# A change to a kernel

A Trainium2 kernel in raw Bass. Each change is traced through the code before it is run; then its result is given, and at the end why.

## The inputs

From the reference program:

~~~python
D_MODEL = 1024
BATCH = 1
SEQ = 256
DEPTH = 2
EPS = 1e-5
HEAD_DIM = 64
SSD_HEADS = 8
SSD_WIDTH = SSD_HEADS * HEAD_DIM
SSD_GROUPS = 2
SSD_STATE = 128
SSD_CHUNK = 128
CONV_K = 4
XBC_WIDTH = SSD_WIDTH + 2 * SSD_GROUPS * SSD_STATE
MOBA_HEADS = 4
MOBA_WIDTH = MOBA_HEADS * HEAD_DIM
MOBA_BLOCK = 256
MOBA_TOPK = 3
MOBA_QBLOCK = 64
SWA_HEADS = 4
SWA_KV_HEADS = 2
SWA_WIDTH = SWA_HEADS * HEAD_DIM
SWA_KV_WIDTH = SWA_KV_HEADS * HEAD_DIM
SWA_WINDOW = 128
SWA_BLOCK = 128
MIX_WIDTH = SSD_WIDTH + MOBA_WIDTH + SWA_WIDTH
N_IN = SSD_WIDTH + XBC_WIDTH + SSD_HEADS + 3 * MOBA_WIDTH + SWA_WIDTH + 2 * SWA_KV_WIDTH
PEER_HEADS = 8
PEER_TOPK = 16
PEER_NKEYS = 128
PEER_EXPERTS = PEER_NKEYS * PEER_NKEYS
PEER_DKEY = 256
PEER_HALF = PEER_DKEY // 2
PEER_CHUNK = 128
NSA_HEADS = 8
NSA_HEAD_DIM = 64
NSA_KV_HEADS = 2
NSA_GROUP = NSA_HEADS // NSA_KV_HEADS
NSA_WIDTH = NSA_HEADS * NSA_HEAD_DIM
KV_WIDTH = NSA_KV_HEADS * NSA_HEAD_DIM
CMP_LEN = 32
CMP_STRIDE = 16
def setup_inputs(seed=0):
    out = dict(first_inputs(seed))
    for name, value in second_inputs(seed + 1).items():
        if name != "x":
            out[name + "_2"] = value
    return out
def setup_inputs(seed=0):
    import zlib
    import numpy as np
    out = dict(_drawn_inputs(seed))
    spreads = {}
    factors = {'norm2_g': 2.884,
     'conv_b': 4.935,
     'ssd_norm_g': 3.953,
     'moba_norm_g': 4.514,
     'swa_sinks': 3.444,
     'swa_norm_g': 4.372,
     'ffn1_pre_g_2': 2.911,
     'ffn1_post_g_2': 3.714,
     'nsa_out_g_2': 3.427,
     'ret_gn_g_2': 6.096,
     'mix_post_g_2': 3.098,
     'xa_pre_g_2': 3.483,
     'xa_post_g_2': 3.343,
     'ffn2_pre_g_2': 5.3,
     'ffn2_post_g_2': 7.359}
    for name, (base, spread) in spreads.items():
        noise = np.random.default_rng([zlib.crc32(name.encode()), seed]).standard_normal(out[name].shape)
        drawn = base * np.exp(spread * noise) if base else spread * noise
        out[name] = __import__('jax').numpy.asarray(drawn.astype(out[name].dtype))
    for name, factor in factors.items():
        out[name] = (out[name] * factor).astype(out[name].dtype)
    return out
~~~

## The kernel

This version passes the check below. Parts that the changes do not touch are left out, as marked.

~~~python
from contextlib import ExitStack
import concourse.bass as bass
import numpy as np
from concourse import mybir
F32 = mybir.dt.float32
F32R = mybir.dt.float32r
BF16 = mybir.dt.bfloat16
U32 = mybir.dt.uint32
ALU = mybir.AluOpType
ACT = mybir.ActivationFunctionType
AX = mybir.AxisListType
P = 128
DEPTH = 2
D = 1024
T = 256
TT = T // P
KC = D // P
NBLK = 512
TILE = KC * NBLK
RING = 4
ADA_DVE = 6
PART = TILE // 2
# ... lines 23 to 28 left out
PH, PK, NKEYS = 8, 16, 128
PROWS = 3
PCOLS = PROWS * PK + 4 * (PK - PROWS)
TURNS = NKEYS // 4
GROUPS = T // 8
CHOOSE = 10
LEAD = 2 * CHOOSE + 1
# ... lines 36 to 45 stand in the diff
FC = D_FF // P
NSA_H, NSA_G = 8, 2
NCMP = (T - 32) // 16 + 1
JP = 16
NORMS_1 = (2 * DEPTH - 1) * TT
RH = 4
XH = 4
C_ID, C_STRICT, C_KEEP, C_CAUS, C_BAND, C_IOTA, C_END = np.cumsum([0, 128, 128, 384, 256, 384, 128]).tolist()
# ... lines 54 to 63 left out
        self.tile_base = tiles_before
# ... lines 65 to 69 left out
        self.tiles = {}
        self.parts = {}
        self.last_part = {}
    def fill(self, name, n, bank=None, times=1, parts=0, of=None, last=None, start=0):
# ... lines 74 to 91 left out
def plan_first(before=None):
# ... lines 93 to 106 left out
    def late(*tiles):
        for j in tiles if not before else ():
            p.fill("late", 1, start=j)
# ... lines 110 to 130 left out
    p.fill("sO", 1)
# ... lines 132 to 141 stand in the diff
    p.fill("U", 1, bank=0, times=TURNS, parts=1)
    p.fill("U", 1, bank=1, times=TURNS, parts=1, start=1)
    if before:
        p.fill("Ux0", 1, bank=1, times=TURNS - AHEAD, parts=1)
    for n, (layer, t, u) in enumerate(expert_order()):
        if before and layer == 0 and u == 1 and t >= AHEAD:
            p.fill("Ux1", 1, bank=3 - t, parts=1, start=t)
# ... lines 149 to 158 stand in the diff
    p.fill_base = [c + b for c, b in zip(before.fill_count, before.fill_base)]
# ... lines 160 to 216 left out
class At:
    def __init__(self, plan, l, banks_filled, banks_emptied, tiles_landed, tiles_used, ps, ring, part):
        self.plan, self.l, self.part = plan, l, part
        self.bf, self.be, self.tl, self.tu = banks_filled, banks_emptied, tiles_landed, tiles_used
        self.ps, self.ring = ps, ring
    def bank(self, name, i=0):
        return self.ps[:, self.plan.fills[name, i][0], :]
# ... lines 224 to 229 left out
    def filled(self, name, i=0, it=0):
# ... lines 231 to 233 left out
        return self.bf[b], self.l * self.plan.fill_count[b] + it + (self.plan.fill_base[b] + n + 1)
    def emptied(self, name, i=0, it=0):
        b, n = self._use(name, i, it)
        return self.be[b], n + 2
    def fill_sem(self, name, i=0):
# ... lines 239 to 261 stand in the diff
    def __init__(self, turn, n, sems):
# ... lines 263 to 269 left out
    def upper_free(self):
        return self.sems["upper_used"], self._count(0)
# ... lines 272 to 275 left out
    def lower_free(self):
        return self.sems["parts_done"], self._count(0)
    def lower(self):
        return self.sems["lower_ready"], self._count(RAW)
    def done(self):
        return self.sems["parts_done"], self._count(SPLIT)
# ... lines 282 to 287 left out
def two_mixers_and_peer_then_nsa_retention_memory(nc, a, out, gates_dram, mem_dram, ada_dram):
    firsts = [plan_first()]
# ... lines 290 to 292 left out
    with ctx:
        def sb(name, n, dt=F32):
            return ctx.enter_context(nc.sbuf_tensor(name, [P, n], dt))
        def sem(name):
            return ctx.enter_context(nc.semaphore(name))
        ring_at = -(-nc.sbuf_base // 32) * 32
        ring = ctx.enter_context(nc.sbuf_tensor("weights", [P, RING, TILE], F32))
        work_at = -(-nc.sbuf_base // 32) * 32
        work = sb("work", 16384)
        scr_at = -(-nc.sbuf_base // 32) * 32
        scr = sb("scr", 6144)
        mod_at = -(-nc.sbuf_base // 32) * 32
        mod = sb("mod", 6 * D)
# ... lines 306 to 311 left out
        cst = sb("cst", C_END)
# ... lines 313 to 322 left out
        upper_ready, upper_used = sem("upper_ready"), sem("upper_used")
        lower_ready, parts_done = sem("lower_ready"), sem("parts_done")
# ... lines 325 to 332 left out
        def S(name):
            if name not in signals:
                signals[name] = sem(name)
            return signals[name]
        def expert_part(l, it, n):
            return Part(it + (firsts[l].turn_base + firsts[l].turns - TURNS), n, piece_sems)
        def part(plan, l, name, i, after=0):
            return Part(l * plan.turns + plan.turn_base, plan.parts[name, i] + after, piece_sems)
# ... lines 341 to 348 left out
        zeros = caus[:, P:2 * P]
        iota = cst[:, C_IOTA:C_IOTA + P]
        def view(buf, at_, n, pat=None, **kw):
            v = buf[:, at_:at_ + n]
            return v.rearrange(pat, **kw) if pat else v
# ... lines 354 to 365 left out
        xs = view(scr, 0, 1024, "p (a n) -> p a n", a=TT)
        xdt = view(scr, 1024, 1024, "p (a n) -> p a n", a=TT)
        Aseg = view(scr, 2048, 768, "p (b n) -> p b n", b=2)
        tmpA = view(work, 0, 1024, "p (b n) -> p b n", b=2)
        tmpX = view(scr, 2048, 2048, "p (a n) -> p a n", a=TT)
# ... lines 371 to 382 stand in the diff
        cand = view(work, 8192, 16 * PCOLS, "p (g n) -> p g n", g=16)
# ... lines 384 to 386 left out
        V16 = view(scr, 0, 512, "p (g k) -> p g k", g=32)
# ... lines 388 to 411 left out
        lower = parts_at("weights_lower", [P, 2, PART], ring_at + 4 * 3 * TILE)
# ... lines 413 to 417 left out
        hid_up = parts_at("hidden_upper", [P, 2, 2, T], h_at)
        hid_lo = parts_at("hidden_lower", [P, 2, 2, T], h_at + 4 * 4 * T)
# ... lines 420 to 466 left out
        EPS1_COL, EPS2_COL = st[:, 320:321], st[:, 321:322]
# ... lines 468 to 475 left out
        def _(sp):
# ... lines 477 to 479 left out
            def load_raw(plan, l, src):
                for (name, i), n in plan.parts.items():
                    e = part(plan, l, name, i)
# ... lines 483 to 485 left out
            k = at(firsts[0], 0)
# ... lines 487 to 493 stand in the diff
            def load_late(s):
                if s >= LATE_BUFS:
                    sp.wait_ge(S("late_used"), s - LATE_BUFS + 1)
                sp.dma_start(late_sub(s), a["ada_l"][s]).then_inc(late_landed[s % LATE_BUFS], 16)
# ... lines 498 to 502 left out
            sp.sem_inc(S("held"), 1)
            for l in range(DEPTH):
# ... lines 505 to 531 left out
                        sp.dma_start(ada_bias_row[0:1, :], a["ada_b"][1:2, tile * NBLK:(tile + 1) * NBLK])\
# ... lines 533 to 536 left out
                def keep_row(tile):
                    sp.wait_ge(*k.emptied("row", tile))
# ... lines 539 to 541 left out
                for n, (layer, t, u) in enumerate(expert_order()):
                    e = expert_part(l, 0, n)
# ... lines 544 to 550 stand in the diff
                            if ada_sub_step(s) + 4 == n:
# ... lines 552 to 565 left out
            sp.wait_ge(S("col_in"), 16 * (1 + DEPTH))
            sp.wait_ge(S("rows_in"), 32 * (DEPTH + 1))
            sp.wait_ge(S("second_done"), DEPTH + 1)
# ... lines 569 to 571 left out
        def _(g):
            for b in range(8):
                g.sem_inc(banks_emptied[b], 1)
            for s in range(RING):
                g.sem_inc(tiles_used[s], 1)
            g.sem_inc(S("first_done"), 1)
            g.sem_inc(S("second_done"), 1)
            g.sem_inc(lower_ready, RAW)
            g.sem_inc(upper_used, SPLIT)
# ... lines 581 to 587 stand in the diff
                g.wait_ge(*part(firsts[l], 0, "wq", 7).lower())
# ... lines 589 to 595 left out
        def _(pe):
# ... lines 597 to 606 left out
                    pe.sem_inc(S("held"), 1)
# ... lines 608 to 616 left out
            def scaled_transposes(k, name, value, busy=0, src=x, signal="diag"):
                if busy:
                    keep_busy(k, name, busy)
                for t in range(TT):
                    pe.wait_ge(S(signal), value + (t + 1))
                    pe.sem_inc(S("held"), 1)
                    for i in range(4):
                        if t == 0:
                            pe.wait_ge(*k.free(name, i))
                        for e in range(2):
                            c = 2 * i + e
                            m = mm(k.bank(name, i)[:, (2 * e + t) * P:(2 * e + t + 1) * P],
                                   src[:, t, c * P:(c + 1) * P], diag[:, t, :], start=True, stop=True,
                                   skip_group_check=True)
# ... lines 631 to 706 left out
                pe.sem_inc(S("held"), 1)
# ... lines 708 to 794 left out
            for l in range(DEPTH):
                k = at(firsts[l], 0)
                def late_sum(*tiles):
                    for j in tiles if l == 0 else ():
                        s = KC * j + KC
                        pe.wait_ge(S("late_used"), s)
                        pe.wait_ge(*k.free("late", j))
                        mm(k.bank("late", j), ones, late_acc[j], start=True, stop=True)\
                            .then_inc(k.fill_sem("late", j), 1)
# ... lines 804 to 812 left out
                        pe.sem_inc(S("held"), 1)
# ... lines 814 to 891 left out
                for i in range(ATT_H):
                    pe.wait_ge(*k.emptied("sPT", i))
# ... lines 894 to 897 left out
                m.then_inc(k.fill_sem("sO"), 1)
# ... lines 899 to 905 left out
                pe.drain().then_inc(k.fill_sem("y", 0), 1)
                pe.drain().then_inc(k.fill_sem("y", 1), 1)
                for i in range(4):
# ... lines 909 to 914 stand in the diff
                    parts_by_feature(k, 0, "wq", i, src=hT1, fresh=(k, "h2T", "upper1", l * 12 + 8))
                for i in range(8):
                    pe.wait_ge(*k.emptied("wq", i))
                for i in range(8):
                    t, hp = i // 4, i % 4
                    pe.wait_ge(*k.free("s", i))
                    for j in range(4):
                        c = 4 * hp + j
                        key = colp[:, K1["k1" if j % 2 == 0 else "k2"]:][:, 0:P]
# ... lines 924 to 930 stand in the diff
                        by_feature(expert_part(l, 0, n), k.bank("U", u), hT1)
# ... lines 932 to 935 left out
                def ada_rows(n):
                    for tile in range(ADA_TILES if l + 1 < DEPTH else 0):
                        if ada_sub_step(KC * tile + KC - 1) + 2 == n:
                            pe.wait_ge(*k.free("row", tile))
                            pe.wait_ge(S("ada_used"), KC * tile + KC)
                            mm(k.bank("row", tile)[0:1, :], ones[:, 0:1], ada_acc[tile % 2], start=True, stop=True,
                               skip_group_check=True).then_inc(k.fill_sem("row", tile), 1)
# ... lines 943 to 946 left out
                for i in range(2):
# ... lines 948 to 951 left out
                    m.then_inc(k.fill_sem("eT", i), 1)
                def gate_group(i):
                    pe.wait_ge(S("hot"), l * GROUPS + (i + 1))
                    for j in range(2):
# ... lines 956 to 959 left out
                        m.then_inc(k.fill_sem("G", j), 1)
# ... lines 961 to 965 left out
# ... lines 966 to 971 stand in the diff
                    def one_pass(src, w):
                        for c in range(2):
                            for t_ in range(TT):
                                for dh in range(2):
                                    m = mm(k.bank("acc", 2 * t_ + dh), src[:, u, c, t_ * P:(t_ + 1) * P],
                                           w[:, c, dh * NBLK:(dh + 1) * NBLK], start=False, stop=False,
                                           skip_group_check=True)
# ... lines 979 to 984 stand in the diff
                    one_pass(hid_up, lo).then_inc(parts_done, 1)
                for n in range(2 * AHEAD, EXPERTS):
# ... lines 987 to 995 stand in the diff
# ... lines 996 to 998 left out
                    for nb in range(2):
                        parts_by_token(k, l, f + "d", 6 * nb, 2 * nb, tiles=6, chunks=FC, src=hid2,
# ... lines 1001 to 1072 left out
                pe.sem_inc(S("held"), 1)
# ... lines 1074 to 1135 left out
                pe.sem_inc(S("held"), 1)
                for i in range(4):
                    pe.wait_ge(*k.emptied("xv", i))
                pe.sem_inc(S("held"), 1)
# ... lines 1140 to 1142 left out
                    pe.sem_inc(S("held"), 1)
# ... lines 1144 to 1156 left out
                for i in range(XH):
                    pe.wait_ge(*k.emptied("xPT", i))
                    pe.wait_ge(*k.free("xO", i))
                    for e in range(2):
                        for c in range(2):
                            v0 = i * 2 * P + e * P
                            m = mm(k.bank("xO", i)[:, e * T:(e + 1) * T], vx[:, c, v0:v0 + P],
                                   PTx[:, i, c * T:(c + 1) * T], start=(c == 0), stop=(c == 1),
                                   skip_group_check=True)
# ... lines 1166 to 1170 left out
        def _(act):
# ... lines 1172 to 1175 left out
            def square_sum(src, junk, col):
                f(junk, src, ACT.Square, scale=float(D) ** -0.5, accum_out=SS[:, col:col + 1])\
                    .then_inc(S("square"), 1)
            def sqrt_table():
                f(stat(322, 1), EPS1_COL, ACT.Sqrt)
            def deviation(n, src, bias, scale=1.0):
                act.drain()
                f(RR[:, n:n + 1], SS[:, src:src + 1], ACT.Sqrt, bias=bias, scale=scale).then_inc(S("deviation"), 1)
# ... lines 1184 to 1199 left out
            def parts_ahead(plan, l, name, first_, n):
                for i in range(first_, first_ + n):
                    if plan.parts[name, i] + SPLIT < len(plan.parts):
                        upper_part(part(plan, l, name, i, after=SPLIT))
            def upper_tokens(k, name, signal, banks=range(4), to=hT_up):
                for i in banks:
                    act.wait_ge(*k.filled(name, i))
                    f(to[:, 2 * i:2 * i + 2, :].rearrange("p c t -> p (c t)"), k.bank(name, i), ACT.Copy)\
# ... lines 1208 to 1214 stand in the diff
            f(cT, craw, ACT.Silu).then_inc(S("cond"), 1)
# ... lines 1216 to 1234 left out
            for l in range(DEPTH):
# ... lines 1236 to 1246 left out
                def late_take(*tiles):
                    for j in tiles if l == 0 else ():
                        c = ADA_BACK[j]
                        take(k, "late", j, mod[:, c * NBLK:(c + 1) * NBLK])
# ... lines 1251 to 1254 left out
                def ahead(name, first_, n=1):
                    parts_ahead(firsts[l], 0, name, first_, n)
# ... lines 1257 to 1314 left out
                upper_tokens(k, "yT", "upper1", (2, 3))
# ... lines 1316 to 1322 stand in the diff
                    deviation(t, t, EPS1_COL)
# ... lines 1324 to 1327 left out
                for n in range(SPLIT):
# ... lines 1329 to 1335 stand in the diff
                        act.wait_ge(S("gated"), l * (2 * TURNS) + (2 * (t - AHEAD) + 2))
# ... lines 1337 to 1358 left out
                    act.sem_inc(S("held"), 1)
# ... lines 1360 to 1400 left out
                if l + 1 < DEPTH:
                    for t in range(TT):
                        act.wait_ge(S("x_peer"), l * TT + (t + 1))
                        square_sum(x[:, t, :], tmpX[:, t, :], t)
                        deviation(t, t, EPS1_COL)
                    act.wait_ge(S("first_done"), l + 2)
# ... lines 1407 to 1427 stand in the diff
                k = at(second, l)
                def upper_gains(name, g0):
                    for i in range(4):
                        act.wait_ge(*k.filled(name, i))
                        act.sem_inc(S("held"), 1)
                        for c in (2 * i, 2 * i + 1):
                            m = f(hT2[0][:, c, :], k.bank(name, i)[:, (c % 2) * T:(c % 2 + 1) * T], ACT.Copy,
                                  scale=colp[:, g0 + c:g0 + c + 1])
# ... lines 1436 to 1445 stand in the diff
                        act.sem_inc(S("held"), 1)
                        m = f(dst[:, 2 * i + e, :], k.bank(name, 2 * i + e)[:, 0:T], ACT.Copy, **kw)
                    m.then_inc(S(signal), 1)
                def after(n, name, i, factor):
                    if i == 2:
                        act.wait_ge(S("first_half"), (l * 4 + (n + 1)) * TT)
                        act.sem_inc(S("held"), 1)
# ... lines 1453 to 1455 left out
                        act.wait_ge(*k.filled(name, i))
# ... lines 1457 to 1464 stand in the diff
                act.sem_inc(S("held"), 1)
                def ffn(name, n):
                    upper_gains(name + "T", K2[name])
                    if name == "f1":
                        upper_part(part(second, l, "f1gu", 1))
                    else:
                        for i in range(4):
                            act.wait_ge(*k.emptied("f2T", i))
# ... lines 1473 to 1475 left out
                    for i in range(0, FC, 2):
                        j = i // 2
                        past = n // 3 * (FC // 2) + j
                        def first_halves(dst, part_):
                            for e in range(2):
                                act.wait_ge(*k.filled(name + "gu", 2 * part_ + e))
                                act.sem_inc(S("held"), 1)
# ... lines 1483 to 1490 left out
                        act.sem_inc(S("held"), 1)
# ... lines 1492 to 1499 left out
                        after(n, name + "d", i, 0.5)
# ... lines 1501 to 1507 stand in the diff
# ... lines 1508 to 1514 left out
                for t in range(TT):
                    act.wait_ge(*k.filled("nsv", t))
                    act.sem_inc(S("held"), 1)
# ... lines 1518 to 1554 left out
                for i in range(4):
# ... lines 1556 to 1562 stand in the diff
                    take(k, "xv", i, vx[:, i % 2, (i // 2) * NBLK:(i // 2 + 1) * NBLK])
# ... lines 1564 to 1583 left out
                for i in range(2, 4):
# ... lines 1585 to 1594 stand in the diff
                for j, (src, junk) in enumerate(parts):
# ... lines 1596 to 1607 left out
            def masked_max(k, name, i, bias, dst, heads, top):
                v.wait_ge(*k.filled(name, i))
                v.sem_inc(S("held"), 1)
# ... lines 1611 to 1617 left out
            def lower_part(p_):
                s = p_.r % SPLIT
                v.wait_ge(*p_.upper())
                v.wait_ge(*p_.lower_free())
                v.tensor_tensor(lower[:, s, :], raw[:, p_.r, :], upper[:, s, :].bitcast(F32), ALU.subtract)\
                    .then_inc(lower_ready, 1)
# ... lines 1624 to 1627 left out
            def lower_tokens(k, name, lower_, signal, before, banks=range(4), upper_=hT_up):
                for n, i in enumerate(banks):
                    v.wait_ge(S(signal), before + (n + 1))
# ... lines 1631 to 1639 left out
            for l in range(DEPTH):
# ... lines 1641 to 1643 left out
                def modulated(half):
                    c = slice(half * NBLK, (half + 1) * NBLK)
                    gain = mod[:, D:2 * D][:, c]
                    if half == 0:
# ... lines 1648 to 1654 stand in the diff
                                           op0=ALU.add, op1=ALU.mult)
                    v.drain()
                    for t in range(TT):
# ... lines 1658 to 1661 left out
                        m.then_inc(S("h1" if half else "h1_half"), 1)
                for i, c_ in enumerate(ADA_FRONT if l == 0 else ()):
# ... lines 1664 to 1667 left out
                    acc = mod[:, c_ * NBLK:(c_ + 1) * NBLK]
# ... lines 1669 to 1674 left out
                def scaled_and_shifted(gain, shift, value, signal):
                    for t in range(TT):
                        v.tensor_tensor(h[:, t, :], x[:, t, :], gain, ALU.mult)
                    for t in range(TT):
                        v.wait_ge(S("deviation"), value + (t + 1))
# ... lines 1680 to 1683 left out
                if l == 0:
# ... lines 1685 to 1688 left out
                    v.wait_ge(*k.slot_over(3))
# ... lines 1690 to 1695 stand in the diff
                def late_pieces(first_, n):
                    for s in range(first_, first_ + n if l == 0 else first_):
                        tile, i = divmod(s, KC)
                        acc = late_acc[tile]
                        v.wait_ge(late_landed[s % LATE_BUFS], 16 * (s // LATE_BUFS) + 16)
                        v.drain()
                        v.scalar_tensor_tensor(out=acc, in0=late_sub(s), scalar=cT[:, i:i + 1], in1=acc,
                                               op0=ALU.mult, op1=ALU.add).then_inc(S("late_used"), 1)
                if l == 0:
                    lower_tokens(k, "hT", hT1[1], "upper1", 2, (2, 3))
                    lower_part(part(firsts[0], 0, "xbc", 1))
                    v.wait_ge(S("late_bias_in"), 16 * len(ADA_BACK))
# ... lines 1708 to 1782 left out
                def decayed(i):
                    v.wait_ge(*k.emptied("seg", i))
                    v.tensor_tensor(Ldec[:, i, :], Ldec[:, i, :], cbm[:, i // 4, :], ALU.mult).then_inc(S("m_ssd"), 1)
                seg_in(0)
                seg_in(1)
# ... lines 1788 to 1793 stand in the diff
                for i in range(ATT_H):
                    masked_max(k, "mS", i, caus, mP[:, i, :], ATT_H, 176)
                v.drain()
# ... lines 1797 to 1802 stand in the diff
                    v.tensor_tensor(xdt[:, t, :].rearrange("p (h d) -> p h d", d=HD),
# ... lines 1804 to 1823 left out
# ... lines 1824 to 1829 stand in the diff
                ahead("z", 1)
# ... lines 1831 to 1847 left out
                parts = [(t, c0, 256, g0) for c0, g0 in ((512, R1["moba"]), (768, R1["swa"])) for t in range(TT)]
# ... lines 1849 to 1860 left out
                for t in range(TT):
                    v.wait_ge(*k.emptied("z", t))
# ... lines 1863 to 1867 left out
                for t in range(TT):
                    v.scalar_tensor_tensor(out=h[:, t, 0:SSD_W], in0=h[:, t, 0:SSD_W], scalar=RS[:, t:t + 1],
# ... lines 1870 to 1877 stand in the diff
                v.scalar_tensor_tensor(out=gain2, in0=gain2, scalar=1.0, in1=rowp[:, R1["n2"]:R1["n2"] + D],
                                       op0=ALU.add, op1=ALU.mult)
                for nb in range(2):
                    c = slice(nb * NBLK, (nb + 1) * NBLK)
                    for t in range(TT):
                        if nb == 1 and t == 0:
                            v.wait_ge(S("early1"), l + 1)
                        else:
                            v.wait_ge(*k.filled("wout", 2 * nb + t))
                        v.tensor_tensor(tmpA[:, t, :], k.bank("wout", 2 * nb + t), mod[:, 2 * D:3 * D][:, c], ALU.mult)\
                            .then_inc(k.empty_sem("wout", 2 * nb + t), 1)
                        v.drain()
                        m = v.tensor_tensor(x[:, t, c], x[:, t, c], tmpA[:, t, :], ALU.add)
# ... lines 1891 to 1905 stand in the diff
                    v.wait_ge(*k.emptied("s", i))
                v.sem_inc(S("held"), 1)
# ... lines 1908 to 1924 left out
                for a0, a1, n, at_ in ((0, PROWS, PK, 0), (PROWS, PK, 4, PROWS * PK)):
                    shape = [P, 16, a1 - a0, n]
                    v.tensor_tensor(cand[:, :, at_:at_ + (a1 - a0) * n].rearrange("p g (a b) -> p g a b", b=n),
# ... lines 1928 to 1931 left out
# ... lines 1932 to 1938 stand in the diff
                    v.tensor_single_scalar(Cd[:, j, :], Cu.rearrange("p g k -> p (g k)"), n, op)
# ... lines 1940 to 1994 left out
                def ada_piece(s):
                    tile, i = divmod(s, KC)
                    acc = ada_acc[tile % 2]
# ... lines 1998 to 2001 left out
                        v.sem_inc(S("held"), 1)
# ... lines 2003 to 2018 left out
                v.wait_ge(*expert_part(l, 0, LEAD + SPLIT - 1).lower())
                for n, (layer, t, u) in enumerate(expert_order()):
                    if n < LEAD:
                        continue
                    if layer == 1 and t + 1 < TURNS:
                        v.wait_ge(*expert_part(l, 0, n).done())
# ... lines 2025 to 2031 stand in the diff
# ... lines 2032 to 2035 left out
                    if l + 1 < DEPTH:
# ... lines 2037 to 2041 left out
                        if n == 122:
                            v.wait_ge(S("mod_in"), 32)
                            v.wait_ge(S("par1_in"), 64)
                            v.sem_inc(S("held"), 1)
# ... lines 2046 to 2056 left out
                        v.tensor_tensor(tmpX[:, t, nb * NBLK:(nb + 1) * NBLK], k.bank("acc", i),
                                        mod[:, 5 * D + nb * NBLK:5 * D + (nb + 1) * NBLK], ALU.mult)\
                            .then_inc(k.empty_sem("acc", i), 1)
                    v.drain()
                    v.tensor_tensor(x[:, t, :], x[:, t, :], tmpX[:, t, :], ALU.add).then_inc(S("x_peer"), 1)
# ... lines 2062 to 2071 left out
                def ahead(name, first_, n=1):
                    parts_ahead(second, l, name, first_, n)
# ... lines 2074 to 2086 left out
                        v.sem_inc(S("held"), 1)
# ... lines 2088 to 2115 left out
                    v.sem_inc(S("held"), 1)
# ... lines 2117 to 2123 left out
                        v.sem_inc(S("held"), 1)
# ... lines 2125 to 2144 left out
                                v.sem_inc(S("held"), 1)
# ... lines 2146 to 2157 left out
                        v.sem_inc(S("held"), 1)
# ... lines 2159 to 2169 left out
                        v.sem_inc(S("held"), 1)
# ... lines 2171 to 2400 left out
    q, key = i[:, None], i[None, :]
# ... lines 2402 to 2446 left out
        z, xbc, dt, mq, mk, mv, sq, sk, sv = np.split(w, np.cumsum([512, 1024, 8, 256, 256, 256, 256, 128]), 1)
# ... lines 2448 to 2494 left out
~~~

## The check

Each version is built for the chip and then run in the instruction-level simulator with its race detector on. The run must end, and the outputs must be finite and agree with the reference within bounds. A version can fail by a data race, a semaphore race, a deadlock, NaN or inf, wrong values, a read of memory that it has not written, or a refusal by the build. The simulator fills memory that was never written with NaN and refuses most reads of bytes that still belong to an earlier tile. The race detector takes semaphore waits and drains, with what follows from them, as order. Queue order serves between TensorE's matmuls and transposes, except in the row-tile case below; on another engine it does not order a compute instruction's write after an earlier compute instruction's read, whatever the distance. It also counts as data races, when nothing orders them, two engines on one PSUM bank and 32-partition quadrant, reads included; two matmuls from different row tiles of one tiling mode into one bank and quadrant; and two Pool instructions in which different Q7 cores both read or both write the same 16 partitions, the cores being counted from each operand's start partition. A wait on an engine's compute instruction covers its earlier compute instructions. Most reads of SBUF or PSUM bytes last written under another tensor's name are refused, padding included.

## Change 1, to the kernel above

~~~diff
--- before.py
+++ after.py
@@ -36,10 +36,11 @@
 AHEAD = CHOOSE + GROUPS // 4 + 2
 ADA_TILES = 6 * D // NBLK
 ADA_SUBS = KC * ADA_TILES
-ADA_FRONT = (6, 7, 8, 9, 2, 0, 3, 1)
-ADA_BACK = (4, 5, 10, 11)
+ADA_FRONT = (8, 9, 2, 0, 3, 1)
+ADA_BACK = (4, 5, 6, 7, 10, 11)
 ADA_LATE = KC * len(ADA_BACK)
-LATE_BUFS = 4
+LATE_BUFS = 7
+FIRST_SLOT = 2
 EXPERTS = 4 * TURNS
 EPS1, EPS2 = 1e-5, 1e-6
 D_FF = 2816
@@ -132,10 +133,11 @@
     p.fill("y", 2)
     p.fill("yT", 4)
     p.fill("wout", 4, last=(2, 2, 3, 3))
+    late(2, 3)
     p.fill("h2T", 4)
     p.fill("wq", 8, parts=1)
     p.fill("s", 8)
-    late(2, 3)
+    late(4, 5)
     p.fill("eT", 2, bank=4)
     p.fill("G", 2, bank=6, times=GROUPS)
     p.fill("acc", 4, bank=4)
@@ -149,10 +151,9 @@
         for tile in range(0 if before else ADA_TILES):
             if ada_sub_step(KC * tile + KC - 1) + 2 == n:
                 p.fill("row", 1, bank=3 - tile, start=tile)
-    p.per_slot = len(p.tiles) // RING
     p.turns = len(p.parts) // 4 + TURNS
     p.turn_base = before.turn_base + before.turns if before else 0
-    assert len(p.tiles) % RING == 0 and len(p.parts) % 4 == 0
+    assert len(p.parts) % 4 == 0
     return p
 def plan_second(before):
     p = Plan([c + b for c, b in zip(before.count, before.bank_base)], 0)
@@ -239,23 +240,24 @@
         return self.bf[self.plan.fills[name, i][0]]
     def empty_sem(self, name, i=0):
         return self.be[self.plan.fills[name, i][0]]
-    def _tile(self, name, i, it):
+    def _tile(self, name, i):
         n = self.plan.tiles[name, i]
-        return n % RING, self.l * self.plan.per_slot + it + (self.plan.tile_base + n // RING)
+        return (n + FIRST_SLOT) % RING, n // RING
     def tile(self, name, i):
-        return self.ring[:, self.plan.tiles[name, i] % RING, :]
+        return self.ring[:, self._tile(name, i)[0], :]
     def landed(self, name, i):
-        s, n = self._tile(name, i, 0)
+        s, n = self._tile(name, i)
         return self.tl[s], 16 * n + 16
     def slot_free(self, name, i):
-        s, n = self._tile(name, i, 0)
+        s, n = self._tile(name, i)
         return self.tu[s], n + 1
     def used_sem(self, name, i):
-        return self.tu[self.plan.tiles[name, i] % RING]
+        return self.tu[self._tile(name, i)[0]]
     def land_sem(self, name, i):
-        return self.tl[self.plan.tiles[name, i] % RING]
+        return self.tl[self._tile(name, i)[0]]
     def slot_over(self, slot):
-        return self.tu[slot], self.l * self.plan.per_slot + (self.plan.tile_base + self.plan.per_slot + 1)
+        tiles = [key for key in self.plan.tiles if self._tile(*key)[0] == slot]
+        return self.tu[slot], len(tiles) + 1
 RAW = 4
 SPLIT = 2
 class Part:
@@ -371,12 +373,13 @@
         final_g = view(scr, 4864, D)
         hT_all = hT[:, :, :].rearrange("p c t -> p (c t)")
         def ada_bias(c):
-            b, at_ = (scr, 0) if c < 4 else (hT_all, 6)
+            b, at_ = (scr, 0) if c < 4 else (hT_all, 8)
             return b[0:1, (c - at_) * NBLK:(c - at_ + 1) * NBLK]
-        late_acc = [view(scr, 2816 + NBLK * j, NBLK) for j in range(4)]
+        late_acc = [view(mod, NBLK * c, NBLK) for c in ADA_BACK]
         def late_sub(s):
             j = s % LATE_BUFS
-            return view(*(((scr, 4864), (scr, 5376), (work, 14888), (work, 15400))[j]), NBLK)
+            return view(*(((scr, 3328), (scr, 3840), (scr, 4352), (scr, 4864), (scr, 5376), (work, 14888),
+                           (work, 15400))[j]), NBLK)
         qT = view(work, 0, 4096, "p (c t) -> p c t", c=16)
         sc = view(work, 8192, 4096, "p (g n) -> p g n", g=32)
         sc2 = view(work, 12288, 4096, "p (g n) -> p g n", g=32)
@@ -487,7 +490,8 @@
             for (name, i), n in firsts[0].tiles.items():
                 sp.sem_inc(S("held"), 1)
                 load(k, name, i, a["ada_w"][n])
-            late_loads = {2: (0, 4), 3: (4, 8), 4: (8, 12), 5: (12, 16), 18: (16, 20), 20: (20, 24), 23: (24, 28)}
+            late_loads = {2: (0, 4), 3: (4, 7), 5: (7, 11), 6: (11, 15), 7: (15, 19), 8: (19, 23), 13: (23, 26),
+                          14: (26, 29), 15: (29, 32), 18: (32, 37), 19: (37, 39), 21: (39, 43), 23: (43, 47)}
             def late_bias_in(tile):
                 c = ADA_BACK[tile] * NBLK
                 sp.dma_start(late_acc[tile][0:1, :], a["ada_b"][0:1, c:c + NBLK]).then_inc(S("late_bias_in"), 16)
@@ -544,7 +548,7 @@
                     sp.wait_ge(*e.raw_free())
                     sp.dma_start(raw[:, e.r, :], a["experts"][l, n]).then_inc(raw_landed[e.r], 16)
                     if l == 0 and n == 1:
-                        for s in range(28, ADA_LATE):
+                        for s in range(47, ADA_LATE):
                             load_late(s)
                     if l + 1 < DEPTH:
                         for s in range(ADA_SUBS):
@@ -581,7 +585,7 @@
             g.sem_inc(parts_done, SPLIT)
             for b in range(2):
                 g.sem_inc(gates_spilled[b], 16)
-            for j in range(4):
+            for j in range(len(ADA_BACK)):
                 g.memset(late_acc[j], 0.0)
             g.drain().then_inc(S("late_zero"), 1)
             for l in range(DEPTH):
@@ -909,6 +913,8 @@
                     if i % 2 == 0:
                         signal, banks = ("att_out", (2, 3)) if i == 0 else ("ssd_out", (0, 1))
                         transposes(k, "yT", h, signal, l * TT, banks=banks)
+                    if i == 3:
+                        late_sum(2, 3)
                     half_by_token(k, 0, "wout", i, src=hT1, fresh=(k, "yT", "upper1", l * 12 + 4, True))
                 transposes(k, "h2T", h, "h2", l * TT, busy=2)
                 for i in range(8):
@@ -924,7 +930,7 @@
                         m = mm(k.bank("s", i)[:, j * P:(j + 1) * P], qT[:, c, t * P:(t + 1) * P], key,
                                start=True, stop=True, skip_group_check=True)
                     m.then_inc(k.fill_sem("s", i), 1)
-                late_sum(2, 3)
+                late_sum(4, 5)
                 def first_layer(n, t, u):
                     pe.wait_ge(*k.free("U", u, t))
                     if t < AHEAD or l == 0:
@@ -966,6 +972,21 @@
                 for i in range(4):
                     pe.wait_ge(*k.free("acc", i))
                     mm(k.bank("acc", i), zeros, cst[:, 0:NBLK], start=True, stop=False, skip_group_check=True)
+                def last_piece(up, lo):
+                    for t_ in range(TT):
+                        for src, w in ((hid_lo, up), (hid_up, up), (hid_up, lo)):
+                            for c in range(2):
+                                for dh in range(2):
+                                    m = mm(k.bank("acc", 2 * t_ + dh), src[:, 1, c, t_ * P:(t_ + 1) * P],
+                                           w[:, c, dh * NBLK:(dh + 1) * NBLK], start=False, stop=False,
+                                           skip_group_check=True)
+                            if t_ == TT - 1 and src is hid_up and w is up:
+                                m.then_inc(upper_used, 1)
+                        if t_ == TT - 1:
+                            m.then_inc(parts_done, 1)
+                        for dh in range(2):
+                            mm(k.bank("acc", 2 * t_ + dh)[:, 0:2], zeros, cst[:, 0:2], start=False, stop=True,
+                               skip_group_check=True).then_inc(k.fill_sem("acc", 2 * t_ + dh), 1)
                 def second_layer(n, t, u):
                     p_ = expert_part(l, 0, n)
                     up, lo = halves_of(p_, 2)
@@ -979,6 +1000,11 @@
                         return m
                     pe.wait_ge(*p_.upper())
                     pe.wait_ge(S("gated"), l * (2 * TURNS) + t * 2 + (u + 1))
+                    if n == EXPERTS - 1:
+                        pe.wait_ge(*p_.lower())
+                        pe.sem_inc(S("held"), 1)
+                        last_piece(up, lo)
+                        return
                     one_pass(hid_lo, up)
                     one_pass(hid_up, up).then_inc(upper_used, 1)
                     pe.wait_ge(*p_.lower())
@@ -987,9 +1013,6 @@
                     layer, t, u = order[n]
                     (first_layer, second_layer)[layer](n, t, u)
                     ada_rows(n)
-                for i in range(4):
-                    mm(k.bank("acc", i)[:, 0:2], zeros, cst[:, 0:2], start=False, stop=True,
-                       skip_group_check=True).then_inc(k.fill_sem("acc", i), 1)
             with pe.Fori(0, DEPTH) as l:
                 k = at(second, l)
                 def ffn(f, n):
@@ -1208,7 +1231,7 @@
                         .then_inc(S(signal), 1)
             act.dma_start(craw, a["c"]).then_inc(S("c_in"), 16)
             act.dma_start(scr[0:1, 0:4 * NBLK], a["ada_b"][0:1, 0:4 * NBLK]).then_inc(S("mod_bias"), 16)
-            act.dma_start(hT_all[0:1, :], a["ada_b"][0:1, 6 * NBLK:10 * NBLK]).then_inc(S("mod_bias"), 16)
+            act.dma_start(hT_all[0:1, 0:2 * NBLK], a["ada_b"][0:1, 8 * NBLK:10 * NBLK]).then_inc(S("mod_bias"), 16)
             act.dma_start(cst[:, :], a["const1"]).then_inc(S("const_in"), 16)
             act.dma_start(x[:, :, :], a["x"][0].rearrange("(a p) n -> p a n", a=TT)).then_inc(S("x_in"), 16)
             act.wait_ge(S("c_in"), 16)
@@ -1316,7 +1339,9 @@
                 root("one", 2 * l + 2)
                 ahead("wout", 0)
                 upper_tokens(k, "yT", "upper1", (0, 1))
-                ahead("wout", 1, 3)
+                ahead("wout", 1, 2)
+                late_take(2, 3)
+                ahead("wout", 3)
                 for t in range(TT):
                     act.wait_ge(S("x_mixed"), l * TT + (t + 1))
                     square_sum(x[:, t, :], tmpX[:, 0, :], t)
@@ -1329,7 +1354,7 @@
                     upper_part(expert_part(l, 0, n))
                 for i in range(1, 8, 2):
                     take(k, "s", i, sc[:, 4 * i:4 * i + 4, :])
-                late_take(2, 3)
+                late_take(4, 5)
                 def gelu(n, t, u):
                     act.wait_ge(*expert_part(l, 0, n).done())
                     if t >= AHEAD:
@@ -1407,21 +1432,28 @@
                     mod_back(5, 6)
             act.wait_ge(S("fin_in"), 16)
             act.wait_ge(S("col_in"), 16)
+            act.wait_ge(S("gated"), DEPTH * 2 * TURNS)
             def rows(l, name, n, signal):
                 act.dma_start(mod[:, R2[name]:R2[name] + n],
                               a["row2"][bass.ds(l, 1), R2[name]:R2[name] + n].broadcast_to([P, n]))\
                     .then_inc(S(signal), 16)
-            for t in range(TT):
-                act.wait_ge(S("x_peer"), (DEPTH - 1) * TT + (t + 1))
-                square_sum(x[:, t, :], h[:, t, :], t)
-                deviation(t, t, EPS1_COL)
-            act.wait_ge(S("first_done"), DEPTH + 1)
             rows(0, "f1", 3 * D, "rows_in")
             rows(0, "nsa", D, "rows_in")
             act.dma_start(memnT.rearrange("p c t -> p (c t)"), mem_dram).then_inc(S("mem_back"), 16)
             act.dma_start(rowp[:, 0:3072], a["const2"][:, 0:3072]).then_inc(S("const2_in"), 16)
             act.dma_start(work[:, 14832:14832 + 1536], a["const2"][:, C2["ret"]:C2["end"]])\
                 .then_inc(S("const2_in"), 16)
+            def before(l, n, t):
+                act.wait_ge(S("x_new"), (l * 4 + n) * TT + (t + 1))
+                square_sum(x[:, t, :], h[:, t, :], 4 + t)
+                deviation(2 + t, 4 + t, EPS2_COL)
+            for t in range(TT):
+                act.wait_ge(S("x_peer"), (DEPTH - 1) * TT + (t + 1))
+                square_sum(x[:, t, :], h[:, t, :], t)
+                deviation(t, t, EPS1_COL)
+            for t in range(TT):
+                before(0, 0, t)
+            act.wait_ge(S("first_done"), DEPTH + 1)
             act.dma_start(mod[:, R2["end"]:R2["end"] + 484], a["const2"][:, C2["cbias"]:C2["ret"]])\
                 .then_inc(S("const2_in"), 16)
             with act.Fori(0, DEPTH) as l:
@@ -1436,10 +1468,6 @@
                         m.then_inc(S("upper_gain"), 1)
                 def ahead(name, first_, n=1):
                     parts_ahead(second, l, name, first_, n)
-                def before(n, t):
-                    act.wait_ge(S("x_new"), (l * 4 + n) * TT + (t + 1))
-                    square_sum(x[:, t, :], h[:, t, :], 4 + t)
-                    deviation(2 + t, 4 + t, EPS2_COL)
                 def first_halves_of(name, dst, i, signal, **kw):
                     for e in range(2):
                         act.wait_ge(*k.filled(name, 2 * i + e))
@@ -1457,8 +1485,6 @@
                     square_sum(k.bank(name, i), h[:, i % 2, (i // 2) * NBLK:(i // 2 + 1) * NBLK], i)
                     if i >= 2:
                         deviation(i - 2, i, SS[:, 4 + i:5 + i], scale=factor ** -2)
-                for t in range(TT):
-                    before(0, t)
                 upper_part(part(second, l, "f1gu", 0))
                 rows(l, "f2", D, "row_f2_in")
                 act.wait_ge(S("col_in"), l * 16 + 16)
@@ -1501,7 +1527,7 @@
                     ahead(name + "d", 11)
                 ffn("f1", 0)
                 for t in range(TT):
-                    before(1, t)
+                    before(l, 1, t)
                 upper_gains("nT", K2["mix"])
                 for i in range(2):
                     ahead("nin", i)
@@ -1556,7 +1582,7 @@
                     ahead("xk", i)
                     first_halves_of("xk", kx, i, "xk_first")
                     if i < TT:
-                        before(2, i)
+                        before(l, 2, i)
                 for i in range(4):
                     if i % 2 == 0:
                         ahead("xv", i, 2)
@@ -1585,10 +1611,12 @@
                     after(2, "xo", i, 1.0)
                 ahead("xo", 3)
                 for t in range(TT):
-                    before(3, t)
+                    before(l, 3, t)
                 rows(l + 1, "f1", 3 * D, "rows_in")
                 rows(l + 1, "nsa", D, "rows_in")
                 ffn("f2", 3)
+                for t in range(TT):
+                    before(l + 1, 0, t)
         @block.vector
         def _(v):
             def mean_squares(parts, n):
@@ -1648,7 +1676,7 @@
                         v.wait_ge(S("n1_in"), 16)
                         v.wait_ge(S("front_deviation"), TT)
                         v.reciprocal(RS[:, 0:TT], RR[:, 0:TT])
-                    for i in range(2 * half + 4, 2 * half + 6):
+                    for i in range(2 * half + 2, 2 * half + 4):
                         v.wait_ge(*k.emptied("ada", i))
                     v.sem_inc(S("held"), 1)
                     v.scalar_tensor_tensor(out=gain, in0=gain, scalar=1.0, in1=rowp[:, R1["n1"]:R1["n1"] + D][:, c],
@@ -1690,6 +1718,7 @@
                     lower_part(part(firsts[0], 0, "xbc", 0))
                 else:
                     scaled_and_shifted(mod[:, D:2 * D], mod[:, 0:D], TT, "h1")
+                    lower_part(part(firsts[l], 0, "xbc", 1))
                     v.memset(xpad[:, :, 0:3], 0.0).then_inc(S("xpad0"), 1)
                 def ahead(name, first_, n=1):
                     parts_ahead(firsts[l], 0, name, first_, n)
@@ -1788,6 +1817,7 @@
                 ahead("mq", 0, 2)
                 seg_in(2)
                 seg_in(3)
+                late_pieces(16, 3)
                 ahead("sq", 0)
                 if l == 0:
                     v.wait_ge(S("mem_kept"), 16)
@@ -1797,6 +1827,7 @@
                 v.tensor_scalar(stat(184, 8), stat(176, 8), -1.0, None, ALU.mult).then_inc(S("mmax"), 1)
                 seg_in(4)
                 seg_in(5)
+                late_pieces(19, 3)
                 ahead("sq", 1)
                 for t in range(TT):
                     v.wait_ge(*k.filled("xs", t))
@@ -1824,6 +1855,7 @@
                 v.drain()
                 for i in range(4):
                     decayed(i)
+                late_pieces(22, 3)
                 ahead("z", 0)
                 for i in (4, 5):
                     decayed(i)
@@ -1870,8 +1902,10 @@
                                            in1=rowp[:, R1["ssd"]:R1["ssd"] + SSD_W], op0=ALU.mult, op1=ALU.mult)\
                         .then_inc(S("ssd_out"), 1)
                 ahead("wout", 0)
+                late_pieces(25, 5)
                 lower_tokens(k, "yT", hT1[1], "upper1", l * 12 + 6, (0, 1))
                 ahead("wout", 1)
+                late_pieces(30, 2)
                 for j in range(2 if l == 0 else 0):
                     v.wait_ge(*k.emptied("late", j))
                 gain2 = mod[:, 4 * D:5 * D]
@@ -1891,15 +1925,17 @@
                         if nb == 1:
                             m.then_inc(S("x_mixed"), 1)
                     v.drain()
+                for j in range(2, 4 if l == 0 else 2):
+                    v.wait_ge(*k.emptied("late", j))
                 scaled_and_shifted(gain2, mod[:, 3 * D:4 * D], 2 * l * TT, "h2")
                 ahead("wout", 2)
                 lower_tokens(k, "h2T", hT1[1], "upper1", l * 12 + 8)
                 ahead("wout", 3)
-                late_pieces(16, 4)
+                late_pieces(32, 4)
                 for i in range(0, 8, 2):
                     ahead("wq", i, 2)
                     take(k, "wq", i, qT[:, 2 * i:2 * i + 2, :])
-                    late_pieces(20 + 2 * i, 4 if i < 6 else 0)
+                    late_pieces(36 + 2 * i, 4 if i < 6 else 0)
                 for i in range(0, 8, 2):
                     take(k, "s", i, sc[:, 4 * i:4 * i + 4, :])
                 for i in range(8):
@@ -1932,7 +1968,7 @@
                 best_16(16, cand, sc_c, Vc, Cu)
                 v.tensor_tensor(gate, Vc[:, :, :], Vc[:, :, 0:1].broadcast_to([P, 16, PK]), ALU.subtract)\
                     .then_inc(S("gmax"), 1)
-                for j in range(2, 4 if l == 0 else 2):
+                for j in range(4, 6 if l == 0 else 4):
                     v.wait_ge(*k.emptied("late", j))
                 for j, (op, n) in enumerate(((ALU.logical_shift_right, 4), (ALU.bitwise_and, 15),
                                              (ALU.logical_shift_right, 2), (ALU.bitwise_and, 3))):
@@ -2025,7 +2061,7 @@
                         gate_hidden(t + 1, u)
                     if n + SPLIT < EXPERTS:
                         lower_part(expert_part(l, 0, n + SPLIT))
-                    elif l + 1 < DEPTH:
+                    elif l + 1 < DEPTH and n + 1 < EXPERTS:
                         lower_part(part(firsts[l + 1], 0, "xbc", n + SPLIT - EXPERTS))
                     if l and layer == 0 and t >= AHEAD:
                         halves_added(t, u)
~~~

### Trace

1. The diff, hunk by hunk.
- Constants: ADA_FRONT has 6 chunks, ADA_BACK 6, LATE_BUFS is 7, FIRST_SLOT is 2.
- Plan: `late(2, 3)` moves before h2T, `late(4, 5)` follows s. `per_slot` goes.
- At: ring slot is `(n + FIRST_SLOT) % RING`, use is `n // RING`. `slot_over` counts tiles.
- Views: `late_acc` moves from scr to mod, `late_sub` gets 7 buffers, and the hT bias row starts at chunk 8.
- SP: new `late_loads` table, tail 47..47. Pool: six memsets.
- PE: `late_sum(2, 3)` inside wout, `late_sum(4, 5)` after s. New `last_piece` for the last expert piece, with acc closings inside it.
- ACT: shorter bias DMA, late takes moved, a wait on `gated`, row/const DMAs hoisted above `first_done`, `before` hoisted out of the loop.
- DVE: modulated indices, late pieces redistributed, waits on late 2..5, last `lower_part` of layer 0 moved into layer 1.

2. Ring slots. Assuming the only ring tiles are the six front ones, n=0..5 give slots 2,3,0,1,2,3 and uses 0,0,0,0,1,1. Slot 3 holds n=1 and n=5, so `slot_over(3)` waits for 3: the initial increment plus two uses. Slot 0 waits for 2. Each landed value is 16 or 32. This closes for the printed uses.

3. Front chunks. `modulated(0)` needs chunks 2 and 0, which are front indices 2 and 3; `range(2 * half + 2, 2 * half + 4)` gives 2,3. Half 1 gives 4,5, chunks 3 and 1. Chunks 8,9 are indices 0,1, taken earlier on the same engine, and a wait covers its earlier instructions. The hT row holds 2*NBLK values for chunks 8,9, and `at_ = 8` matches.

4. Late accumulators in mod. The chunks are 4,5,6,7,10,11, disjoint from the front. Pool zeroes them, the bias arrives, DVE accumulates, PE reads after `late_used`, and ACT overwrites the same columns after `filled`. Readers: 2D:3D waits late 0,1. 3D:4D waits the new `range(2, 4)` before `scaled_and_shifted(gain2, ...)`. 5D:6D waits late 4,5. Earlier hidden users of these mod columns cannot be judged.

5. Late pieces. The printed calls give 16–18, 19–21, 22–24, 25–29, 30–31, 32–35, 36–39, 40–43, 44–47. All 48 appear if the hidden ones still give 0–15. PE's `late_sum(2, 3)` needs 24 and 32; pieces 30,31 precede DVE's wait for wout. Could a load and a piece block each other? Load 36 needs `late_used` 30, reached before the second wout `ahead`. Load 42 needs 36, reached before the wq calls. Load 46 needs 40, reached before `ahead("wq", 2, 2)`. Load 47 needs 41, reached in the piece group 40–43, and piece 47 comes after the wq 4 call. No cycle shows.

6. Late buffers. scr 3328..4864 lay inside the old accumulators, and 4864..5888 were old buffers. Does `tmpX[:, 0, :]` as junk in the x_mixed loop touch them? It ends at 3072, below 3328. That closes; other views of these bytes are left out.

7. The moved lower part. At l=0, n=126 still lowers next xbc 0, and n=127 now lowers nothing. Layer 1 lowers xbc 1 after `scaled_and_shifted`, so the sequence stays 0,1. It waits on part 127's done, which PE signals in `last_piece`. The path from acc to x_peer to deviation needs no xbc 1 lower. Closed.

8. `last_piece` counts. t_=0 runs 12 matmuls into acc 0,1 and closes them. t_=1 runs 12 into acc 2,3. `upper_used` fires once after the last use of `up`, `parts_done` once after `lo`. DVE reading acc 0,1 while PE writes acc 2,3 uses different banks. PSUM is in order.

9. What did the old closings also order? In the old code all four `fill_sem("acc", i)` increments came after every expert matmul. So `filled("acc", 0)` meant that hid_up and hid_lo had been fully read. Now acc 0 and acc 1 are signalled before the t_=1 matmuls, which still read `src[:, 1, c, 128:256]` from hid_lo and hid_up.

10. Where do these buffers live? `hid_up = parts_at("hidden_upper", [P, 2, 2, T], h_at)` has 1024 elements, and `hid_lo` follows at `h_at + 4 * 4 * T`, 4096 bytes later. Together they are 8192 bytes, exactly TT*D fp32 values, the size of `h`. The definition of `h_at` is left out; the name and size place the pair on `h`. Then `h[:, 0, :]` is all of hid_up, and hid_up[:, 1] is floats 512..1023 of it.

11. Who writes h next? In the last layer DVE multiplies acc 0 and 1, drains, adds into `x[:, 0, :]` and increments `x_peer`. ACT waits `x_peer` at (DEPTH-1)*TT + 1 = 3, then runs `square_sum(x[:, t, :], h[:, t, :], t)` with t=0, writing `h[:, 0, :]` as junk. Its chain leads back only to the t_=0 closings. The added wait, `gated` at 128, is signalled before PE reads the hidden values, so it does not help either. `first_done` comes after the squares.

12. Could anything else order it? The t_=1 reads are covered by acc 2, acc 3 or the final `parts_done`. The printed ACT lines wait for none of these before the t=0 square. The DVE lines just before the acc multiply are left out, but `x_peer` per t is still incremented separately. For t=1 acc 2,3 are needed, so `h[:, 1, :]` is safe. Layer 0 writes its junk to tmpX, and its later DVE write to h follows acc 2,3; that case is safe.

13. Remaining hoists. `rows(0, "f1", 3 * D)` and nsa write mod while DVE still reads 5D:6D. The offsets R2 are hidden, and the one DMA at `R2["end"]` stays after `first_done`, which fits rows below 5D. memnT's place is hidden. The hoisted `before` uses l+1 at the loop end, giving x_new (l*4+4)*TT + t+1, consistent.

14. Weighing: the plan, ring and late counts close. The fault met is ACT's write of `h[:, 0, :]` in the last layer, unordered with PE's t_=1 reads of hid_up. It holds on every schedule, since no semaphore or drain links the two. The forecast is a data race; the residual doubt is the hidden `h_at` and hidden DVE waits.

Verdict before the run: it fails with a data race (chance of passing: 21 in 100).

### Result

The version failed with a data race.

~~~text
RaceCondition: Single-core race (core 0)
WRITE(h) without proper synchronization with prior op READ(hidden_upper_54) which is PE instruction #11763, but this WRITE is only synchronized with PE instructions through #11753.
Prior Instruction I-15615 :  PE Matmult out=[dt.float32@ps_set+3584:[[4096, 128], [1, 512]]] in=[dt.float32r@weights_lower_52_set+2560:[[4096, 128], [1, 512]], dt.float32r@hidden_upper_54_set+640:[[1024, 128], [1, 128]]] start_tensor_calc=False stop_tensor_calc=False tile_size=(128, 128) tile_position=(0, 0) 
Current Instruction I-23089 : ACT Activation wait:S[x_peer]>=3 out=[dt.float32@h_set:[[2048, 128], [1, 1024]], dt.float32@stats_set:[[384, 128], [1, 1]]] in=[dt.float32@x_res_set:[[2048, 128], [1, 1024]], 0, 0.03125, 0] func=ActivationFunctionType.Square  update:S[square]++1
~~~

## Trying a fix

Step 11 found this: ACT's Square waiting for `x_peer>=3` writes `h` over hid_up. `hidden_upper_54` offset 640 is u=1, c=0, t_=1; `weights_lower` makes it PE #11763's `lo` pass. Synchronization reaches only #11753. Before t=0, ACT needs the last expert part's `done()`, signalled after t_=1's reads.

~~~diff
--- before.py
+++ after.py
@@ -1448,4 +1448,5 @@
                 square_sum(x[:, t, :], h[:, t, :], 4 + t)
                 deviation(2 + t, 4 + t, EPS2_COL)
+            act.wait_ge(*expert_part(DEPTH - 1, 0, EXPERTS - 1).done())
             for t in range(TT):
                 act.wait_ge(S("x_peer"), (DEPTH - 1) * TT + (t + 1))
~~~

The awaited `parts_done` increment sits on the final hid_up with `lo` matmul of t_=1, so it covers every earlier PE read of both hidden buffers. PE needs nothing that ACT issues after this wait, so no cycle appears, and later increments follow on PE. The risk is a hidden second fault: the hoisted DMAs into left-out views, or the extra `before(l + 1, 0, t)` at the loop's end writing `h`. Passing is somewhat more likely than not. Chance of passing: 77 in 100.

The patched version passed the check.

The pass confirms that `done()` of the last expert part orders ACT's t=0 junk write behind PE's t_=1 reads; the patched version was not run on a chip. The patch cures the fault and gives up the overlap of that square with those matmuls. Waiting for `x_peer` of t=1 before both squares would also serve. The forecast's "PE needs nothing that ACT issues after this wait" holds only up to that `parts_done` increment: `upper_part(part(second, l, "f1gu", 0))` comes later.

## Why change 1 failed

The deciding rule is that a signal orders only what its engine had finished when it was raised, together with what the waits before it had already ordered. Previously all four closings followed every expert matmul, so `x_peer` covered the reads of both hidden buffers.

The Trainium skill's architecture page says engines run independently and unsynced access to the same memory is a real hazard. A chip can therefore feed squares into acc 2 and acc 3; whether timing hides it was not run.

The trace in hindsight. Steps 9 to 12 decided it, and they hold. Recounting the slots, late pieces 16 to 47, load 46 needing 40, `gated` 128 and the 12 matmuls per t_ agrees. Steps 2, 4, 5 and 6 rested partly on left-out lines, step 10 took the place of `h_at` from a name and a size, and step 13 left the `R2` offsets open. The first result settles that the hidden buffer lies on `h` and that no hidden DVE wait orders the pair. The pass of the patched version leaves the late pieces, ring slots, hoisted DMAs and the extra `before(l + 1, 0, t)` without a fault in the simulator, though none was tested alone.

To carry over. When a completion signal is split so that one half fires earlier, list every buffer the remaining instructions still read and check each write that the early signal releases, including junk outputs written through an aliased name.
